# A change to a kernel

A Trainium2 kernel in raw Bass. Each change is traced through the code before it is run; then its result is given, and at the end why.

## The inputs

From the reference program:

~~~python
D_MODEL = 1024
BATCH = 1
SEQ = 256
DEPTH = 2
N_MIXERS = 2
N_CONV_LAYERS = (DEPTH + 1) // 2
N_POOL_LAYERS = DEPTH // 2
CONV_WIDTH = 3
POOL_WINDOWS = (2, 4, 8, 16)
N_POOL_GROUPS = len(POOL_WINDOWS)
POOL_GROUP_W = D_MODEL // N_POOL_GROUPS
N_KEYS = 128
N_EXPERTS = N_KEYS * N_KEYS
PEER_HEADS = 8
PEER_TOPK = 16
D_QUERY = 256
D_HALF = D_QUERY // 2
TOK_CHUNK = 128
N_MOD = 6
EPS = 1e-6
kernel_name = "hybrid_shortconv_pool_peer_adaln"
_drawn_inputs = setup_inputs
def setup_inputs(seed: int = 0) -> dict:
    key = jax.random.key(seed)
    ks = jax.random.split(key, 20)
    D = D_MODEL
    nrm = lambda k, shape, s: jax.random.normal(k, shape, jnp.float32) * s
    inv = D ** -0.5
    return {
        "x": nrm(ks[0], (BATCH, SEQ, D), 1.0),
        "c": nrm(ks[1], (BATCH, D), 1.0),
        "norm1_g": 1.0 + nrm(ks[2], (DEPTH, D), 0.05),
        "norm2_g": 1.0 + nrm(ks[3], (DEPTH, D), 0.05),
        "w_mod": nrm(ks[4], (DEPTH, D, N_MOD * D), 0.5 * inv),
        "b_mod": nrm(ks[5], (DEPTH, N_MOD * D), 0.02),
        "conv_w_in": nrm(ks[6], (N_CONV_LAYERS, D, 3 * D), inv),
        "conv_w": nrm(ks[7], (N_CONV_LAYERS, CONV_WIDTH, D), CONV_WIDTH ** -0.5),
        "conv_w_out": nrm(ks[8], (N_CONV_LAYERS, D, D), inv),
        "pool_w_in": nrm(ks[9], (N_POOL_LAYERS, D, D), inv),
        "pool_w_grp": nrm(ks[10], (N_POOL_LAYERS, N_POOL_GROUPS, POOL_GROUP_W, POOL_GROUP_W), POOL_GROUP_W ** -0.5),
        "pool_scale": 1.0 + nrm(ks[11], (N_POOL_LAYERS, D), 0.1),
        "pool_w_out": nrm(ks[12], (N_POOL_LAYERS, D, D), inv),
        "peer_w_q": nrm(ks[13], (DEPTH, D, PEER_HEADS * D_QUERY), inv),
        "peer_k1": nrm(ks[14], (DEPTH, N_KEYS, D_HALF), D_HALF ** -0.5),
        "peer_k2": nrm(ks[15], (DEPTH, N_KEYS, D_HALF), D_HALF ** -0.5),
        "peer_u": nrm(ks[16], (DEPTH, N_EXPERTS, D), inv),
        "peer_v": nrm(ks[17], (DEPTH, N_EXPERTS, D), 0.5),
        "final_g": 1.0 + nrm(ks[18], (D,), 0.05),
    }
def setup_inputs(seed=0):
    import zlib
    import numpy as np
    out = dict(_drawn_inputs(seed))
    spreads = {}
    factors = {}
    for name, (base, spread) in spreads.items():
        noise = np.random.default_rng([zlib.crc32(name.encode()), seed]).standard_normal(out[name].shape)
        drawn = base * np.exp(spread * noise) if base else spread * noise
        out[name] = __import__('jax').numpy.asarray(drawn.astype(out[name].dtype))
    for name, factor in factors.items():
        out[name] = (out[name] * factor).astype(out[name].dtype)
    return out
~~~

## The kernel

This version passes the check below. Parts that the changes do not touch are left out, as marked.

~~~python
from contextlib import ExitStack
import concourse.bass as bass
from concourse import mybir
F32 = mybir.dt.float32
F32R = mybir.dt.float32r
BF16 = mybir.dt.bfloat16
U32 = mybir.dt.uint32
ALU = mybir.AluOpType
ACT = mybir.ActivationFunctionType
AX_X = mybir.AxisListType.X
P = 128
D = 1024
DC = D // P
# ... lines 14 to 17 left out
MODS = 6
HEADS = 8
KEYS = 128
TOPK = 16
# ... lines 22 to 24 left out
AHEAD = 3
WINDOWS = (16, 8, 4, 2)
PAD = max(WINDOWS)
TAPS = 3
SET = 8
SETS = P // SET
# ... lines 31 to 33 left out
BANKS = 4
FOLDS = BANKS + KEYS - FIRST_SET
# ... lines 36 to 43 left out
C_BM = 40
C_CW = C_BM + LAYERS * MODS * DC
C_PS = C_CW + TAPS * DC
C_FG = C_PS + DC
C_IOTA = C_FG + DC
# ... lines 49 to 55 stand in the diff
    at, n = {}, 0
    for layer, runs in enumerate(STREAM):
        for name, tiles in runs:
            at[layer, name] = n
            n += tiles
    return at, n
class Steps:
    def __init__(self, eng, sem):
        self.eng, self.sem, self.n = eng, sem, 0
# ... lines 65 to 70 left out
    def link(self, ins):
        self.need(self.did(ins))
def program(nc, small, x_in, k_t, w_mod, conv_in, conv_out, query, up, down, pool_in, pool_group, pool_out,
            x_spill, out):
    AT, TILES = places()
    tiles_of = {("conv_in", 0): conv_in, ("conv_out", 0): conv_out, ("pool_in", 1): pool_in,
                ("pool_group", 1): pool_group, ("pool_out", 1): pool_out}
    for layer in range(LAYERS):
        for name, src in (("query", query), ("up", up), ("down", down)):
            tiles_of[name, layer] = src[layer]
    with ExitStack() as ctx:
        def sb(name, shape, dt):
            return ctx.enter_context(nc.sbuf_tensor(name, shape, dt))
        def sem(name):
            return ctx.enter_context(nc.semaphore(name))
        A = sb("acts", [P, KEYS * T], F32)
        raw = sb("raw", [P, RING, D], F32)
        high = [sb(f"high{s}", [P, DC, P], F32R) for s in range(RING)]
        low = [sb(f"low{s}", [P, DC, P], F32R) for s in range(RING)]
        mov = sb("mov", [P, DC, 2, T], F32R)
        mov_h, mov_l = mov[:, :, 0], mov[:, :, 1]
        sm = sb("sm", [P, SMALL], F32)
        mod = sb("mod", [P, MODS * DC], F32)
        gs = sb("gs", [P, DC], F32)
        cact = sb("cact", [P, DC], F32)
        ctmp = sb("ctmp", [P, DC], F32)
        ones = sb("ones", [P, P], F32)
# ... lines 98 to 120 left out
        macc = part(4096, MODS * D).rearrange("p (m n) -> p m n", m=MODS)
# ... lines 122 to 124 left out
        mhead = part(B0, 2 * DC * D).rearrange("p (m k n) -> p m k n", m=2, k=DC)
# ... lines 126 to 132 left out
        vp = part(B0, 2 * (T + 2)).rearrange("p (s t) -> p s t", s=2)
# ... lines 134 to 141 left out
        E = part(B0, TC * D).rearrange("p (tc n) -> p tc n", tc=TC)
        B1 = TURN * T
        Q = part(B1, 2 * HEADS * T).rearrange("p (n t) -> p n t", n=2 * HEADS)
        S = part(B1 + 4096, ROWS * 2 * KEYS)
# ... lines 146 to 157 left out
        nothing = hot2[:].rearrange("p a b c d -> p (a b c d)").bitcast(F32)
# ... lines 159 to 166 left out
        gp = psum("gp", 2)
        acc = psum("acc", 4)
        raw_full = [sem(f"raw_full{s}") for s in range(RING)]
        high_ready = sem("high_ready")
        low_ready = sem("low_ready")
# ... lines 172 to 178 left out
        mhead_in = [sem(f"mhead_in{n}") for n in range(len(HEAD))]
        mtile_in = [sem(f"mtile_in{n}") for n in range(2)]
        shift2_in = [sem(f"shift2_in{n}") for n in range(2)]
        shift2_used = sem("shift2_used")
        mtile_used = sem("mtile_used")
        next_in = [sem(f"next_in{n}") for n in range(NEXT)]
        next_used = sem("next_used")
# ... lines 186 to 191 stand in the diff
        const_ready = sem("const_ready")
        cexp = sem("cexp")
        x_ready = sem("x_ready")
        warmed = sem("warmed")
        sq_done, stat_done, sd_done = sem("sq_done"), sem("stat_done"), sem("sd_done")
# ... lines 197 to 216 left out
        GROUP = range(AT[1, "pool_group"], AT[1, "pool_group"] + 4)
        def tile_row(s):
            return raw[:, s]
        def taken_of(n, v):
            return v[:, 0:D // 2] if isinstance(n, int) and n in GROUP else v
        def flat(t):
            return t[:].rearrange("p a b -> p (a b)")
        def side(m):
            return acc[:, m % 4] if m % 4 < 2 else ps[:, m % 4 - 2]
        def turned_back(c):
            b = (ps, acc)[c // 4]
# ... lines 228 to 230 left out
        def _(sp):
            sp.sem_inc(mtile_used, 2)
            sp.sem_inc(next_used, NEXT)
            sp.dma_start(sm[:], small).then_inc(small_in, 16)
            def load(layer, name, j, s):
                n0 = AT[layer, name]
                static = isinstance(j, int)
                if not static or n0 + j >= RING:
                    sp.wait_ge(low_ready, j + (n0 - RING + 1))
                src = tiles_of[name, layer]
                src = src[j] if static else src[bass.ds(j, 1)].rearrange("a p n -> (a p) n")
                sp.dma_start(tile_row(s), src).then_inc(raw_full[s], 16)
            def load_mod(layer, m, k, t, slot):
# ... lines 244 to 261 stand in the diff
                    load(0, "conv_out", t - 24, t % RING)
                for u in range(2 * DC):
                    if behind[u] == t:
                        load_mod(0, *mods[u], u, u % 2)
                if t in shift2:
                    n = shift2[t]
                    sp.wait_ge(macc_done, 1)
                    if n >= 2:
                        sp.wait_ge(shift2_in[n % 2], (n // 2) * 16)
                    sp.dma_start(mhead[:, 1, n], w_mod[0, n * P:(n + 1) * P, 3 * D:4 * D]
                                 ).then_inc(shift2_in[n % 2], 16)
            def run(layer, name, tiles, first=0):
                with sp.Fori(0, tiles // RING) as i:
                    for s in range(RING):
                        load(layer, name, i * RING + (first + s), s)
            def clear(layer, at):
                cols = bass.ds(at, CHUNK) if not isinstance(at, int) else slice(at, at + CHUNK)
                sp.dma_start(rows[layer][:, cols], nothing).then_inc(zeroed[layer], 16)
            sp.wait_ge(const_ready, 5)
            for layer in range(LAYERS):
                if layer == 1:
                    run(1, "pool_in", 8)
                    for q in range(4):
                        sp.wait_ge(low_ready, GROUP[q] - RING + 1)
                        sp.dma_start(raw[:, q, 0:D // 2], pool_group[q][:, 0:D // 2]).then_inc(raw_full[q], 16)
                    run(1, "pool_out", 8)
                for j in range(16):
                    load(layer, "query", j, j % RING)
                    if j % 2:
                        k = j // 2
                        if layer == 0:
                            sp.wait_ge(shift2_used, k + 1)
                        else:
                            sp.wait_ge(z_ready, DC)
                        sp.dma_start(mhead[:, 1, k], w_mod[layer, k * P:(k + 1) * P, 5 * D:6 * D]
# ... lines 297 to 299 left out
                if layer == 0:
                    for j in range(8):
                        load(0, "up", j, j % RING)
                        clear(0, (8 + j) * CHUNK)
                    with sp.Fori(0, CHUNKS // 2) as i:
                        for s in range(RING):
                            load(0, "up", i * RING + (8 + s), s)
# ... lines 307 to 314 left out
                sp.wait_ge(wl_ready, (2 * layer + 1) * HALF)
                sp.wait_ge(spilled, 16 * (layer + 1))
                sp.dma_start(A[:, 0:DC * T], x_spill).then_inc(reloaded, 16)
                if layer == 1:
                    run(1, "down", HALF - RING, HALF + RING)
                else:
                    sp.dma_start(keys, k_t[1]).then_inc(keys_in, 16)
                    for j in range(HALF):
                        if j >= RING:
                            load(0, "down", HALF + j, j % RING)
                        if j % 8 < NEXT:
                            t = j // 8 * NEXT + j % 8
                            m, k = t // DC, t % DC
                            sp.wait_ge(next_used, t + 1)
                            sp.dma_start(ntile[:, j % 8], w_mod[1, k * P:(k + 1) * P, m * D:(m + 1) * D]
                                         ).then_inc(next_in[j % 8], 16)
            for n in range(4):
                sp.wait_ge(xr_done, 4 * DC + 2 * n + 2)
                sp.dma_start(out[:, 2 * n * T:(2 * n + 2) * T],
                             A[:, B0 + 2 * n * T:B0 + (2 * n + 2) * T]).then_inc(stored, 16)
            sp.wait_ge(stored, 4 * 16)
        @block.gpsimd
        def _(pool):
            nc.gpsimd.memset(ones[:], 1.0).then_inc(const_ready, 1)
            nc.gpsimd.memset(eps[:], EPS).then_inc(const_ready, 1)
            nc.gpsimd.memset(zeros[:], 0.0).then_inc(const_ready, 1)
            nc.gpsimd.memset(macc[:, 2:MODS].rearrange("p m n -> p (m n)"), 0.0).then_inc(const_ready, 1)
            nc.gpsimd.memset(nothing, 0.0).then_inc(const_ready, 1)
            def add_gates(layer, p):
# ... lines 344 to 346 left out
                for k in range(TOPK):
                    col = p * TOPK + k
                    nc.gpsimd.indirect_dma_start(
                        table[layer], bass.IndirectOffsetOnAxis(ap=DEST[:, col:col + 1], axis=0),
                        GT0[:, col:col + 1], None,
                        compute_op=ALU.add).then_inc(landed, 16)
# ... lines 353 to 359 left out
            for layer in range(LAYERS):
# ... lines 361 to 364 left out
                for s in range(WRING):
                    if s == 1:
                        pool.wait_ge(product, AT[layer, "down"] + RING)
# ... lines 368 to 372 left out
        def _(act):
            act.sem_inc(evac_act, 2)
            act.sem_inc(evac_dve, 2)
            def round_tile(n, s):
                act.wait_ge(product, n + 1)
                nc.scalar.activation(taken_of(n, flat(high[s])), taken_of(n, tile_row(s)), ACT.Copy
                                     ).then_inc(high_ready, 1)
            def arrived(k, s):
                act.wait_ge(raw_full[s], k * 16)
            def ahead(i, n0, s):
                t = s + AHEAD
                arrived(i + (n0 // RING + t // RING + 1), t % RING)
                round_tile(i * RING + (n0 + t), t % RING)
            def second_half(i, n, bank_, to):
                act.wait_ge(product, i * RING + (n + 1 + RING))
                nc.scalar.activation(to, bank_[:, T:2 * T], ACT.Copy).then_inc(half_out, 1)
# ... lines 389 to 395 left out
            def norm(k):
                if k == 0:
                    act.wait_ge(x_in_s, 16)
                    for c in range(DC):
                        square(c)
                elif k % 2:
                    act.dma_start(x_spill, flat2(X)).then_inc(spilled, 16)
                act.wait_ge(stat_done, k + 1)
                nc.scalar.activation(sd, gp[:, 0, 0:TC], ACT.Sqrt, bias=eps[:, 0:1],
# ... lines 405 to 420 stand in the diff
                for c in range(DC):
                    act.wait_ge(*free(c))
                    act.wait_ge(*ready(c))
                    nc.scalar.activation(mov_h[:, c], Z[:, c], ACT.Copy).then_inc(mh_done, 1)
            def only_round(n0, tiles):
# ... lines 426 to 428 left out
            def conv_in_rounds(n0):
                for t in range(3 * DC - 1):
                    ahead(t // RING, n0, t % RING)
                    if t % 3 == 0:
                        act.wait_ge(evac_dve, 2 + t)
                        act.wait_ge(product, n0 + t + 1 + RING)
                        nc.scalar.activation(cs[:, t // 3 % 2], ps[:, t % 2, 0:T], ACT.Copy).then_inc(evac_dve, 1)
# ... lines 436 to 446 left out
            nc.scalar.activation(ctmp[:], sm[:, C_C:C_C + DC], ACT.Exp, scale=-1.0).then_inc(cexp, 1)
            act.wait_ge(const_ready, 2)
            load_table(ACT.Sqrt)
            for layer in range(LAYERS):
                norm_k = 2 * layer
                norm(norm_k)
                if layer == 0:
                    conv_in_rounds(AT[0, "conv_in"])
                    round_and_square(AT[0, "conv_out"], 24)
                else:
                    n0 = AT[1, "pool_in"]
                    for j in range(8):
                        ahead(j // RING, n0, j % RING)
                        act.wait_ge(product, n0 + j + 1 + RING)
                        nc.scalar.activation(UP[:, j, PAD:PAD + T], ps[:, j % 2, 0:T], ACT.Copy).then_inc(evac_dve, 1)
                    split_z(lambda c: (product, AT[1, "pool_group"] + RING), lambda c: (z_ready, c + 1))
                    n0 = AT[1, "pool_group"]
                    for j in range(4):
                        ahead(0, n0, j)
                        act.wait_ge(product, n0 + j + 1 + RING)
                        for c in range(2 * j, 2 * j + 2):
                            nc.scalar.activation(mov_h[:, c], side(j)[:, (c % 2) * T:(c % 2 + 1) * T], ACT.Copy,
                                                 scale=sm[:, C_PS + c:C_PS + c + 1]).then_inc(mh_done, 1)
# ... lines 470 to 515 left out
                k0 = layer * FOLDS + BANKS
                def place(i, s):
                    return A[:, bass.ds(i * (RING * T) + (FIRST_SET + s) * T, T)]
                def gelu_sum(i, s):
                    act.wait_ge(folded, i * RING + (k0 + s + 1))
# ... lines 521 to 530 left out
                def last_gelu(j):
                    act.wait_ge(folded, k0 + j - FIRST_SET + 1)
                    h = A[:, j * T:(j + 1) * T]
                    nc.scalar.activation(h, h, ACT.Gelu).then_inc(evac_act, 1)
                def weight(g, s, group):
                    act.wait_ge(weighed, group + (layer * GROUPS + 1))
                    nc.scalar.activation(mov_h[:, s], A[:, bass.ds(g * T, T)] if not isinstance(g, int)
                                         else A[:, g * T:(g + 1) * T], ACT.Copy).then_inc(wh_ready, 1)
# ... lines 539 to 573 left out
                def evac(b):
                    act.wait_ge(acc_done, 3 * layer + b + 1)
                    nc.scalar.activation(E[:, b % 2, (b // 2) * 512:(b // 2 + 1) * 512], acc[:, b, :], ACT.Copy
                                         ).then_inc(acc_out_act, 1)
                def squares(c0):
                    for c in range(c0, c0 + DC // 2):
# ... lines 580 to 590 left out
            norm(4)
        @block.vector
        def _(dve):
            steps = Steps(dve, step)
            did, need, link = steps.did, steps.need, steps.link
            def turn(v, n):
                return v.rearrange("p (r n) -> p r n", n=n)
            def rest_of(n):
                if n < TILES:
                    dve.wait_ge(high_ready, n + 1)
                    w = taken_of(n, flat(high[n % RING])).bitcast(F32)
                    nc.vector.tensor_tensor(taken_of(n, flat(low[n % RING])), taken_of(n, tile_row(n % RING)),
                                            w, ALU.subtract).then_inc(low_ready, 1)
            def slot(n):
                rest_of(n + AHEAD)
            dve.wait_ge(cexp, 1)
            link(nc.vector.tensor_scalar(ctmp[:], ctmp[:], 1.0, None, ALU.add))
            link(nc.vector.reciprocal(ctmp[:], ctmp[:]))
            link(nc.vector.tensor_tensor(cact[:], ctmp[:], sm[:, C_C:C_C + DC], ALU.mult))
            link(nc.vector.tensor_tensor(own, eye, sm[:, C_IOTA:C_IOTA + KEYS], ALU.mult))
            link(nc.vector.tensor_reduce(tok[:], own, AX_X, ALU.add))
            link(nc.vector.tensor_copy(twice, sm[:, C_IOTA:C_IOTA + KEYS].unsqueeze(2).broadcast_to([P, KEYS, 2])))
            link(nc.vector.tensor_copy(iota, twice))
            link(nc.vector.tensor_reduce(same32[:, 0:32], eye.rearrange("p (r i) -> p i r", i=32), AX_X, ALU.add))
            nc.vector.tensor_copy(same32[:, 32:P].rearrange("p (r i) -> p r i", i=32),
                                  same32[:, 0:32].unsqueeze(1).broadcast_to([P, 3, 32])).then_inc(same_ready, 1)
            def add_mod(m, tile, k, first):
                c = cact[:, k:k + 1]
# ... lines 619 to 635 stand in the diff
                    nc.vector.tensor_tensor(mod[:, a:b], gp[:, 1, a:b], sm[:, bm + a:bm + b],
                                            ALU.add).then_inc(mod_taken, 4)
                else:
                    for r in range(4):
                        q = slice(32 * r, 32 * r + 32)
                        got = gp[q, 1, 4 * a:4 * b].rearrange("p (n four) -> p n four", four=4)[:, :, r]
                        nc.vector.tensor_tensor(mod[q, a:b], got, sm[q, bm + a:bm + b], ALU.add
                                                ).then_inc(mod_taken, 1)
                dve.wait_ge(mod_taken, 4 * sums[0])
# ... lines 645 to 654 stand in the diff
                link(nc.vector.reciprocal(rstd, sd))
                for tc in range(TC):
# ... lines 657 to 664 stand in the diff
                    link(nc.vector.scalar_tensor_tensor(gs[:], scale, 1.0, sm[:, g0:g0 + DC], ALU.add, ALU.mult))
                    weight = gs[:]
                else:
                    weight = sm[:, C_FG:C_FG + DC]
                if k == 2:
                    rest_of(AT[1, "pool_in"] + 1)
                dve.wait_ge(spread_done, k + 1)
                if k < 4:
                    shift = mod[:, (3 * (k % 2)) * DC:(3 * (k % 2) + 1) * DC]
                def scaled(c):
                    dst = xr[:, c] if k < 4 else A[:, B0 + c * T:B0 + (c + 1) * T]
                    nc.vector.scalar_tensor_tensor(dst, X[:, c], weight[:, c:c + 1], gp[:, 0, T:2 * T], ALU.mult,
                                                   ALU.mult).then_inc(xr_done, 1)
                def rest(c):
                    moved[0] += 1
                    dve.wait_ge(mh_done, moved[0])
# ... lines 681 to 700 stand in the diff
                    moved[0] += 1
                    dve.wait_ge(mh_done, moved[0])
                    nc.vector.tensor_tensor(mov_l[:, c], Z[:, c], mov_h[:, c].bitcast(F32),
                                            ALU.subtract).then_inc(ml_done, 1)
            def bank(n0, j):
# ... lines 706 to 708 left out
            def use_mtile(m, k, t, slot_):
                dve.wait_ge(mtile_in[slot_], t)
                add_mod(m, mtile[:, slot_], k, False).then_inc(mtile_used, 1)
            def shift2(c):
# ... lines 713 to 715 left out
                add_mod(3, mhead[:, 1, c], c, c == 0).then_inc(shift2_used, 1)
            def residual(n0, layer):
                t0 = layer * (DC - 2)
                def add_squares(c):
# ... lines 720 to 722 left out
                    nc.vector.tensor_tensor(total, sq[:, 0] if c == 1 else total, sq[:, c],
                                            ALU.add).then_inc(total_done, 1)
                for c in range(DC):
# ... lines 726 to 730 left out
                    if layer == 0 and c == 0:
                        finish_mod(0, 2, 3)
# ... lines 733 to 736 left out
                    nc.vector.scalar_tensor_tensor(X[:, c], ps[:, c % 2, 0:T], mod[:, 2 * DC + c:2 * DC + c + 1],
                                                   X[:, c], ALU.mult, ALU.add).then_inc(evac_dve, 1)
# ... lines 739 to 742 left out
            def retrieval(layer, n0):
# ... lines 744 to 750 left out
                def index(p, r, side):
                    a = ((2 * p + r) * 2 + side) * TOPK
                    return IDX[:, a:a + TOPK]
# ... lines 754 to 756 left out
                def numbers(p):
# ... lines 758 to 794 left out
                    one = slice(p * TOPK, (p + 1) * TOPK)
# ... lines 796 to 801 left out
                    nc.vector.scalar_tensor_tensor(DEST[:, one], PLACE, float(P),
                                                   tok[:].broadcast_to([P, TOPK]),
                                                   ALU.mult, ALU.add).then_inc(picked, 1)
# ... lines 805 to 878 left out
                dve.sem_inc(pick_done, 1)
                while tile[0] < FIRST_SET:
                    beside()
                dve.sem_inc(folded, BANKS - 2)
                for n in (1, 0):
                    dve.wait_ge(evac_act, 2 + layer * (16 + KEYS) + 16 + FIRST_SET - n)
                    dve.sem_inc(folded, 1)
# ... lines 886 to 889 left out
                nc.vector.tensor_copy(idx1[:], gp[:, 0, 0:P]).then_inc(turned_out, 1)
                nc.vector.tensor_copy(idx2[:], gp[:, 0, P:2 * P]).then_inc(turned_out, 1)
                full = gp[:, 1, 0:P].rearrange("p (h two) -> p h two", two=2)
                rest = gate_rest.rearrange("p (h two) -> p h two", two=2)
                link(nc.vector.tensor_copy(gate[:, :, 0], full))
                nc.vector.tensor_tensor(rest, full, gate[:, :, 0], ALU.subtract).then_inc(turned_out, 1)
                dve.wait_ge(turned_out, 3 * (layer + 1))
                link(nc.vector.tensor_copy(gate[:, :, 1], rest))
                link(nc.vector.tensor_tensor(rest, rest, gate[:, :, 1], ALU.subtract))
                link(nc.vector.tensor_copy(gate[:, :, 2], rest))
            def hots(half, k):
# ... lines 901 to 912 left out
                nc.vector.tensor_tensor(
                    hot1[:, u].rearrange("p h n e two -> p (h n) e two"),
                    eq.unsqueeze(2).broadcast_to([P, PAIRS, PARTS, HALF, 2]).rearrange("p h n e two -> p h n (e two)"),
                    parts.unsqueeze(2).broadcast_to([P, PAIRS * PARTS, HALF, 2]), ALU.mult).then_inc(hot1_ready, 1)
            def weigh(layer, half, k):
# ... lines 918 to 921 left out
                g = gp[:, u, :].rearrange("p (t g) -> p g t", t=SET)
                nc.vector.tensor_tensor(a, a, g, ALU.mult).then_inc(weighted, 1)
            def weigh_first(layer, q):
                dve.wait_ge(wt_in[q % WRING], 16 * (layer * (GROUPS // WRING) + q // WRING + 1))
                a = A[:, WTILES * q * T:WTILES * (q + 1) * T].rearrange("p (g t) -> p g t", t=T)[:, :, 0:P]
                nc.vector.tensor_tensor(a, a, wt[q % WRING].rearrange("p (g t) -> p g t", t=P),
                                        ALU.mult).then_inc(weighed, 1)
            halves = [0]
            def fold(bank_, at):
                halves[0] += 1
                dve.wait_ge(half_out, halves[0])
                return nc.vector.tensor_tensor(A[:, at:at + T], bank_[:, 0:T], A[:, at:at + T], ALU.add)
            def two_sets(half, k):
                for n in range(2):
                    weigh(layer, half, k + n)
                for n in range(2, 4):
                    if k + n < SETS:
# ... lines 939 to 945 stand in the diff
                        q = j % 2
                        w = [sm[:, C_CW + k * DC + j:C_CW + k * DC + j + 1] for k in range(TAPS)]
                        slot(n0 + 3 * j)
                        use_mtile(2, j, (j + 1) * 16, 0)
# ... lines 950 to 954 left out
                        nc.vector.tensor_tensor(vp[:, q, 2:2 + T], p, cs[:, q], ALU.mult).then_inc(evac_dve, 1)
                        dve.wait_ge(evac_dve, 2 + 3 * j + 2)
                        link(nc.vector.tensor_scalar(cv[:, 0], vp[:, q, 0:T], w[0], None, ALU.mult))
                        link(nc.vector.scalar_tensor_tensor(cv[:, 1], vp[:, q, 1:1 + T], w[1], cv[:, 0],
                                                            ALU.mult, ALU.add))
                        three = did(nc.vector.scalar_tensor_tensor(cv[:, 2], vp[:, q, 2:2 + T], w[2], cv[:, 1],
                                                                   ALU.mult, ALU.add))
# ... lines 962 to 967 left out
                        nc.vector.tensor_tensor(Z[:, j], ps[:, (3 * j + 2) % 2, 0:T], cv[:, 2],
                                                ALU.mult).then_inc(evac_dve, 1)
# ... lines 970 to 979 left out
                    residual(AT[0, "conv_out"], 0)
                    norm(1)
                else:
                    norm(2)
                    n0 = AT[1, "pool_in"]
                    link(nc.vector.memset(UP[:, :, 0:PAD], 0.0))
                    def window(g, w):
# ... lines 987 to 989 left out
                        while span < w:
                            dst = spare[0]
                            lo = 2 * span - 1
                            link(nc.vector.tensor_tensor(dst[:, :, lo:end], src[:, :, lo:end],
                                                         src[:, :, lo - span:end - span], ALU.add))
# ... lines 995 to 1012 left out
                    for j in range(4):
                        moved[0] += 2
                        dve.wait_ge(mh_done, moved[0])
                        for c in range(2 * j, 2 * j + 2):
                            nc.vector.scalar_tensor_tensor(
                                mov_l[:, c], side(j)[:, (c % 2) * T:(c % 2 + 1) * T], sm[:, C_PS + c:C_PS + c + 1],
                                mov_h[:, c].bitcast(F32), ALU.mult, ALU.subtract).then_inc(ml_done, 1)
                        dve.wait_ge(ml_done, moved[0])
                        dve.sem_inc(evac_dve, 1)
# ... lines 1022 to 1027 left out
                for j in range(16):
# ... lines 1029 to 1033 left out
                    if j % 2:
# ... lines 1035 to 1038 left out
                        add_mod(5, mhead[:, 1, k], k, k == 0).then_inc(gate2_used, 1)
# ... lines 1040 to 1083 left out
                for g in range(AHEAD):
                    low_weight(HALF + g)
                for j in range(HALF - AHEAD):
                    slot(n0 + HALF + j)
                    low_weight(HALF + j + AHEAD)
                    i, q = j // 8, j % 8
                    if layer == 0 and q < NEXT:
# ... lines 1091 to 1098 left out
                        add_mod(m, ntile[:, q], k, k == 0).then_inc(next_used, 1)
# ... lines 1100 to 1102 left out
                def evac(b):
                    nc.vector.tensor_copy(E[:, b % 2, (b // 2) * 512:(b // 2 + 1) * 512], acc[:, b, :]
                                          ).then_inc(acc_out_dve, 1)
                def add_to_x(c0):
                    for c in range(c0, c0 + DC // 2):
                        if c % 2 == 0:
                            dve.wait_ge(back, (layer * DC + c) // 2 + 1)
                        nc.vector.scalar_tensor_tensor(X[:, c], turned_back(c),
                                                       mod[:, 5 * DC + c:5 * DC + c + 1], X[:, c],
                                                       ALU.mult, ALU.add).then_inc(x_ready, 1)
                dve.wait_ge(acc_done, 3 * layer + 2)
                evac(1)
                if layer == 0:
                    finish_mod(1, 0, NEXT)
                dve.wait_ge(reloaded, 16 * (layer + 1))
                add_to_x(0)
                for c in range(1, DC // 2):
# ... lines 1120 to 1122 left out
                    nc.vector.tensor_tensor(total, sq[:, 0] if c == 1 else total, sq[:, c],
                                            ALU.add).then_inc(half_done, 1)
# ... lines 1125 to 1127 left out
                slot(n0 + KEYS - 3)
                dve.wait_ge(x_ready, DC * (layer + 1))
            norm(4)
        @block.tensor
        def _(pe):
# ... lines 1133 to 1148 stand in the diff
                sums[0] += 1
                quartered[0] += m1 - m0
                pe.wait_ge(quarters_done, quartered[0])
                n = D // 32
                nc.tensor.matmul(gp[:, 1, m0 * n:m1 * n], same32[:],
                                 msum[:, m0:m1].rearrange("p m n -> p (m n)"),
                                 start=True, stop=True).then_inc(msum_done, 1)
            def keep_warm(n):
                for _ in range(n):
                    nc.tensor.matmul(acc[:, 3, 0:P], zeros[:], zeros[:], start=True, stop=True)
            def token_sums(src, first, last):
                for tc in range(TC):
                    ins = nc.tensor.matmul(gp[:, 0, tc:tc + 1], src[:, tc * P:(tc + 1) * P], ones[:, 0:1],
                                           start=(first and tc == 0), stop=last, skip_group_check=True)
                if last:
                    ins.then_inc(stat_done, 1)
            def square_sums(k, c0, c1):
                for c in range(c0, c1):
# ... lines 1167 to 1172 left out
            def spread(k):
                for tc in range(TC):
                    pe.wait_ge(diag_done, TC * k + tc + 1)
                    ins = nc.tensor.matmul(gp[:, 0, T + tc * P:T + (tc + 1) * P], ones[:], diag[:, tc],
                                           start=True, stop=True)
                ins.then_inc(spread_done, 1)
            moved = [0]
            def moving(c):
                pe.wait_ge(ml_done, moved[0] * DC + c + 1)
            def first_two(layer, name, evac, evac0):
                late = name == "conv_in"
                pe.wait_ge(low_ready, AT[layer, name] + (1 if late else 2))
                pe.wait_ge(evac, evac0 + 2)
                def one(s, w, m, c, first, last):
                    return nc.tensor.matmul(ps[:, s, 0:T], w[s][:, c], m[:, c], start=first, stop=last)
                for c in range(DC):
                    pe.wait_ge(mh_done, moved[0] * DC + c + 1)
                    for s in range(2):
                        one(s, high, mov_h, c, c == 0, False)
                        if s == 0 or not late:
                            one(s, low, mov_h, c, False, False)
                if late:
                    pe.wait_ge(low_ready, AT[layer, name] + 2)
                    for c in range(DC):
                        one(1, low, mov_h, c, False, False)
                lag = DC // 2
                for c in range(DC + lag):
                    if c < DC:
                        moving(c)
                        ins = one(0, high, mov_l, c, False, c == DC - 1)
                        if c == DC - 1:
                            ins.then_inc(product, 1)
                    if c >= lag:
                        ins = one(1, high, mov_l, c - lag, False, c - lag == DC - 1)
                ins.then_inc(product, 1)
            def three(dst, s, c, mv, first, last, skip=False):
                for n, (w, m) in enumerate(((high, mov_h), (high, mov_l), (low, mov_h))):
                    ins = nc.tensor.matmul(dst, w[s][:, c], m[:, mv], start=(first and n == 0),
                                           stop=(last and n == 2), skip_group_check=skip)
                return ins
            def side_by_side(b, s, freeing=False):
                for c in range(DC if freeing else 0):
                    nc.tensor.matmul(b, high[s][:, c], flat(mov[:, c]), start=(c == 0),
                                     stop=(c == DC - 1), skip_group_check=True)
                    ins = nc.tensor.matmul(b[:, 0:T], low[s][:, c], mov_h[:, c], start=False,
                                           stop=(c == DC - 1), skip_group_check=True)
# ... lines 1219 to 1222 left out
                for c in range(DC):
                    nc.tensor.matmul(b, high[s][:, c], flat(mov[:, c]), start=(c == 0),
                                     stop=(c == DC - 1), skip_group_check=True)
                for c in range(DC):
                    ins = nc.tensor.matmul(b[:, 0:T], low[s][:, c], mov_h[:, c], start=False,
                                           stop=(c == DC - 1), skip_group_check=True)
                return ins
            def project(layer, name, i, s, evac, evac0, last=False):
                pe.wait_ge(low_ready, i * RING + (AT[layer, name] + s + 1))
# ... lines 1232 to 1240 left out
                if last:
                    pe.wait_ge(freed, (layer + 1) * DC)
                    pe.sem_inc(product, 1)
                else:
                    ins.then_inc(product, 1)
            def run(layer, name, tiles, evac, evac0, behind_norm=False):
# ... lines 1247 to 1254 left out
                            project(layer, name, i, RING + s, evac, evac0)
                for s in range(tiles - RING, tiles):
                    project(layer, name, 0, s, evac, evac0, name == "conv_in" and s == tiles - 1)
                if name != "query":
                    moved[0] += 1
# ... lines 1260 to 1276 stand in the diff
                        if j == 0:
                            pe.wait_ge(same_ready, 1)
                            add_quarters(2, 3)
                    moved[0] += 1
                    total_sums(1)
                    add_quarters(3, 5)
                else:
                    pe.wait_ge(evac_act, 2 + out_act)
                    run(1, "pool_in", 8, evac_dve, 32, True)
                    for s in range(RING):
                        pe.wait_ge(low_ready, AT[1, "pool_group"] + s + 1)
# ... lines 1288 to 1298 left out
                keep_warm(12)
                spread(2 * layer + 1)
                keep_warm(13)
                run(layer, "query", 16, evac_act, out_act, True)
                n0 = AT[layer, "up"]
                def up_tile(i, first, s, per=RING):
                    pe.wait_ge(low_ready, i * per + (n0 + first + s + 1))
# ... lines 1306 to 1309 left out
                def scores(n):
# ... lines 1311 to 1313 left out
                    elif n == 1:
                        pe.wait_ge(mod_taken, 4 * sums[0])
                    else:
                        pe.wait_ge(score_out, 8 * layer + n - 1)
                    for q in range(4):
                        tc, hs = q // 2, 2 * n + q % 2
                        ins = nc.tensor.matmul(gp[:, n % 2, q * P:(q + 1) * P], Q[:, hs, tc * P:(tc + 1) * P],
                                               keys[:, hs % 2], start=True, stop=True)
                    ins.then_inc(score_done, 1)
                def scatter(half, i, k, per=0):
                    k0 = (2 * layer + half) * SETS
                    u = k % 2
                    pe.wait_ge(hot1_ready, i * per + (k0 + k + 1))
# ... lines 1327 to 1349 left out
                def late_tile(i, s, freeing=False):
                    pe.wait_ge(low_ready, i * 12 + (n0 + FIRST_SET + s + 1))
# ... lines 1352 to 1366 left out
                for half in range(2):
# ... lines 1368 to 1378 left out
                    def arrived(i, s, per=RING):
                        pe.wait_ge(low_ready, i * per + (n0 + half * HALF + s + 1))
                        pe.wait_ge(wl_ready, i * per + (layer * KEYS + half * HALF + s + 1))
# ... lines 1382 to 1405 left out
                def turn_back(c0):
                    pe.wait_ge(acc_out_act, 2 * layer + c0 // 4 + 1)
                    pe.wait_ge(acc_out_dve, 2 * layer + c0 // 4 + 1)
# ... lines 1409 to 1427 left out
def kernel(**inputs):
# ... lines 1429 to 1439 left out
    pool_in = tiles(a["pool_w_in"][0]).reshape(groups, -1, P, D)[::-1].reshape(DC, P, D)
# ... lines 1441 to 1446 left out
        np.broadcast_to(np.arange(P, dtype=np.float32), (P, P)), np.eye(P, dtype=np.float32),
        np.broadcast_to(counts, (P, counts.size))], axis=1)
# ... lines 1449 to 1455 left out
        "conv_in": tiles(a["conv_w_in"][0])[order],
# ... lines 1457 to 1475 left out
~~~

## The check

Each version is built for the chip and then run in the instruction-level simulator with its race detector on. The run must end, and the outputs must be finite and agree with the reference within bounds. A version can fail by a data race, a semaphore race, a deadlock, NaN or inf, wrong values, a read of memory that it has not written, or a refusal by the build. The simulator fills memory that was never written with NaN and refuses most reads of bytes that still belong to an earlier tile.

## Change 1, to the kernel above

~~~diff
--- before.py
+++ after.py
@@ -49,7 +49,8 @@
 C_EYE = C_IOTA + P
 C_CNT = C_EYE + P
 SMALL = C_CNT + len(WINDOWS) * PAD
-HEAD = [(1, 0, 1), (1, 1, 1), (1, 2, 2), (1, 4, 2), (1, 6, 2), (0, 0, 2), (0, 2, 2), (0, 4, 2), (0, 6, 1), (0, 7, 1)]
+HEAD = [(m, k) for m in (1, 0) for k in range(DC)]
+RAW_K = (1, 3, 5)
 STREAM = [[("conv_in", 24), ("conv_out", 8), ("query", 16), ("up", KEYS), ("down", KEYS)],
           [("pool_in", 8), ("pool_group", 4), ("pool_out", 8), ("query", 16), ("up", KEYS), ("down", KEYS)]]
 def places():
@@ -186,6 +187,7 @@
         gate2_in = [sem(f"gate2_in{n}") for n in range(DC)]
         gate2_used = sem("gate2_used")
         macc_done = sem("macc_done")
+        shift_half = sem("shift_half")
         msum_done = sem("msum_done")
         quarters_done, same_ready = sem("quarters_done"), sem("same_ready")
         mod_taken = sem("mod_taken")
@@ -244,18 +246,15 @@
                 sp.wait_ge(mtile_used, t + 1)
                 sp.dma_start(mtile[:, slot], w_mod[layer, k * P:(k + 1) * P, m * D:(m + 1) * D]
                              ).then_inc(mtile_in[slot], 16)
-            for n, (m, k, ks) in enumerate(HEAD):
+            for n, (m, k) in enumerate(HEAD):
                 if n == 2:
                     sp.dma_start(A[:, 0:DC * T], x_in).then_inc(x_in_s, 16)
-                if n == len(HEAD) - 2:
-                    load(0, "conv_in", 0, 0)
-                sp.dma_start(mhead[:, m, k:k + ks],
-                             w_mod[0, k * P:(k + ks) * P, m * D:(m + 1) * D].rearrange("(k p) n -> p k n", p=P)
+                sp.dma_start(mhead[:, m, k], w_mod[0, k * P:(k + 1) * P, m * D:(m + 1) * D]
                              ).then_inc(mhead_in[n], 16)
             mods = [(m, k) for k in range(DC) for m in (2, 4)]
             behind = [3 + 3 * (u // 2) + 2 * (u % 2) for u in range(2 * DC)]
             shift2 = {10: 0, 18: 1, 24: 2, 25: 3, 27: 4, 28: 5, 30: 6, 31: 7}
-            for t in range(1, 32):
+            for t in range(32):
                 if t < 24:
                     load(0, "conv_in", t, t % RING)
                 elif t < 32:
@@ -405,16 +404,22 @@
                                      scale=1.0 / D).then_inc(sd_done, 1)
                 if k == 4:
                     return
+                def first_tile(n):
+                    arrived(1, n)
+                    nc.scalar.activation(flat(high[n]), tile_row(n), ACT.Copy).then_inc(high_ready, 1)
                 if k == 0:
-                    for n in range(AHEAD):
-                        arrived(1, n)
-                        nc.scalar.activation(flat(high[n]), tile_row(n), ACT.Copy).then_inc(high_ready, 1)
+                    first_tile(0)
                 shift = mod[:, (3 * (k % 2)) * DC:(3 * (k % 2) + 1) * DC]
-                act.wait_ge(mod_taken, 4 * (2, 4, 6, 6)[k])
+                act.wait_ge(mod_taken, 6 if k == 0 else 4 * (2, 4, 6, 6)[k])
                 for c in range(DC):
+                    if k == 0 and c == DC // 2:
+                        first_tile(1)
+                        act.wait_ge(mod_taken, 8)
                     act.wait_ge(xr_done, DC * k + c + 1)
                     nc.scalar.activation(mov_h[:, c], xr[:, c], ACT.Identity,
                                          bias=shift[:, c:c + 1]).then_inc(mh_done, 1)
+                if k == 0:
+                    first_tile(2)
             def flat2(v):
                 return v.rearrange("p c t -> p (c t)")
             def split_z(free, ready):
@@ -619,17 +624,20 @@
                 if first:
                     return nc.vector.tensor_scalar(macc[:, m], tile, c, None, ALU.mult)
                 return nc.vector.scalar_tensor_tensor(macc[:, m], tile, c, macc[:, m], ALU.mult, ALU.add)
-            def head_mod(m):
-                for n, (block_, k0, ks) in enumerate(HEAD):
-                    if block_ == m:
-                        dve.wait_ge(mhead_in[n], 16)
-                        for k in range(k0, k0 + ks):
-                            link(add_mod(m, mhead[:, m, k], k, k == 0))
-                dve.sem_inc(macc_done, 1)
+            def head_block(m, k, n0=0, n1=D):
+                dve.wait_ge(mhead_in[HEAD.index((m, k))], 16)
+                v, c, to = mhead[:, m, k, n0:n1], cact[:, k:k + 1], macc[:, m, n0:n1]
+                if k == 0:
+                    return nc.vector.tensor_scalar(to, v, c, None, ALU.mult)
+                return nc.vector.scalar_tensor_tensor(to, v, c, to, ALU.mult, ALU.add)
+            def finish_shift(c0, c1):
+                dve.wait_ge(shift_half, c0 // (DC // 2) + 1)
+                nc.vector.tensor_tensor(mod[:, c0:c1], acc[:, 0, c0:c1], sm[:, C_BM + c0:C_BM + c1],
+                                        ALU.add).then_inc(mod_taken, 2)
             sums = [0]
             def finish_mod(layer, m0, m1):
                 sums[0] += 1
-                dve.wait_ge(msum_done, sums[0])
+                dve.wait_ge(msum_done, sums[0] - (sums[0] > 2))
                 a, b = m0 * DC, m1 * DC
                 bm = C_BM + layer * MODS * DC
                 if sums[0] <= 2:
@@ -645,10 +653,12 @@
             def quarters(m):
                 nc.vector.tensor_reduce(msum[:, m], macc[:, m].rearrange("p (j i) -> p j i", i=32), AX_X, ALU.add,
                                         apply_transpose=True).then_inc(quarters_done, 1)
-            def norm(k, shift_last=None):
+            def norm(k):
                 g0 = (C_N1, C_N2)[k % 2] + (k // 2) * DC
                 if k == 0:
-                    head_mod(1)
+                    for n in range(DC - 1):
+                        link(head_block(1, n))
+                    head_block(1, DC - 1).then_inc(macc_done, 1)
                 if k == 1:
                     finish_mod(0, 3, 5)
                 dve.wait_ge(sd_done, k + 1)
@@ -657,8 +667,7 @@
                     nc.vector.tensor_scalar(diag[:, tc], eye, rstd[:, tc:tc + 1], None, ALU.mult
                                             ).then_inc(diag_done, 1)
                 if k == 0:
-                    head_mod(0)
-                    link(nc.vector.memset(vp[:, :, 0:TAPS - 1], 0.0))
+                    link(head_block(0, 0))
                     finish_mod(0, 1, 2)
                 if k < 4:
                     scale = mod[:, (3 * (k % 2) + 1) * DC:(3 * (k % 2) + 2) * DC]
@@ -681,20 +690,37 @@
                     nc.vector.scalar_tensor_tensor(mov_l[:, c], xr[:, c], shift[:, c:c + 1],
                                                    mov_h[:, c].bitcast(F32), ALU.add,
                                                    ALU.subtract).then_inc(ml_done, 1)
-                for c in range(DC):
-                    if k == 0 and c == 2:
-                        rest_of(0)
-                        shift_last()
-                    scaled(c)
                 if k == 0:
-                    rest_of(1)
-                if k == 2:
-                    rest_of(AT[1, "pool_in"] + 2)
-                if k < 4:
+                    link(head_block(0, 2))
+                    scaled(0)
+                    scaled(1)
+                    link(head_block(0, 4))
+                    for c in range(2, 6):
+                        scaled(c)
+                    link(head_block(0, 6))
+                    for h in range(2):
+                        head_block(0, 7, h * D // 2, (h + 1) * D // 2).then_inc(macc_done, 1)
+                    scaled(6)
+                    scaled(7)
+                    finish_shift(0, DC // 2)
+                    finish_shift(DC // 2, DC)
+                    sums[0] += 1
+                    rest_of(0)
+                    dve.wait_ge(mod_taken, 8)
                     for c in range(DC):
                         rest(c)
-                if k == 0:
+                        if c == 1:
+                            rest_of(1)
+                    link(nc.vector.memset(vp[:, :, 0:TAPS - 1], 0.0))
                     rest_of(2)
+                else:
+                    for c in range(DC):
+                        scaled(c)
+                    if k == 2:
+                        rest_of(AT[1, "pool_in"] + 2)
+                    if k < 4:
+                        for c in range(DC):
+                            rest(c)
             moved = [0]
             def split_z(c0=0, c1=DC):
                 for c in range(c0, c1):
@@ -939,7 +965,7 @@
                         hots(half, k + n)
             for layer in range(LAYERS):
                 if layer == 0:
-                    norm(0, lambda: finish_mod(0, 0, 1))
+                    norm(0)
                     n0 = AT[0, "conv_in"]
                     dve.wait_ge(const_ready, 4)
                     for j in range(DC):
@@ -1133,16 +1159,22 @@
             pe.sem_inc(product, RING)
             pe.wait_ge(const_ready, 3)
             sums = [0]
-            def mod_products(m, c0=0, c1=DC):
+            def sum_scale():
+                sums[0] += 1
+                for c in range(DC):
+                    ins = nc.tensor.matmul(gp[:, 1, DC + c:DC + c + 1], macc[:, 1, c * P:(c + 1) * P],
+                                           ones[:, 0:1], start=True, stop=True)
+                ins.then_inc(msum_done, 1)
+            def raw_shift(k):
+                pe.wait_ge(mhead_in[HEAD.index((0, k))], 16)
+                for c in range(DC):
+                    nc.tensor.matmul(acc[:, 0, c:c + 1], mhead[:, 0, k, c * P:(c + 1) * P], cact[:, k:k + 1],
+                                     start=(k == RAW_K[0] and c == 0), stop=False, skip_group_check=True)
+            def sum_shift(c0, c1):
                 for c in range(c0, c1):
-                    ins = nc.tensor.matmul(gp[:, 1, m * DC + c:m * DC + c + 1], macc[:, m, c * P:(c + 1) * P],
-                                           ones[:, 0:1], start=True, stop=True)
-                return ins
-            def sum_mod(m):
-                if sums[0]:
-                    pe.wait_ge(mod_taken, 4 * sums[0])
-                sums[0] += 1
-                mod_products(m).then_inc(msum_done, 1)
+                    ins = nc.tensor.matmul(acc[:, 0, c:c + 1], macc[:, 0, c * P:(c + 1) * P], ones[:, 0:1],
+                                           start=False, stop=True, skip_group_check=True)
+                ins.then_inc(shift_half, 1)
             quartered = [0]
             def add_quarters(m0, m1):
                 pe.wait_ge(mod_taken, 4 * sums[0])
@@ -1260,17 +1292,23 @@
             for layer in range(LAYERS):
                 out_act = layer * (16 + KEYS)
                 if layer == 0:
+                    keep_warm(80)
                     square_sums(0, 0, DC)
+                    keep_warm(40)
                     pe.wait_ge(macc_done, 1)
-                    sum_mod(1)
+                    sum_scale()
                 spread(2 * layer)
                 if layer == 1:
                     keep_warm(13)
                 if layer == 0:
-                    keep_warm(80)
-                    pe.wait_ge(macc_done, 2)
-                    sum_mod(0)
-                    keep_warm(20)
+                    for k in RAW_K:
+                        raw_shift(k)
+                    keep_warm(6)
+                    for h in range(2):
+                        pe.wait_ge(macc_done, 2 + h)
+                        sum_shift(h * DC // 2, (h + 1) * DC // 2)
+                    sums[0] += 1
+                    keep_warm(6)
                     run(0, "conv_in", 24, evac_dve, 0, True)
                     for j in range(DC):
                         project(0, "conv_out", j // RING, j % RING, evac_dve, 24)
~~~

### Trace

1. Hunks in order.
- `HEAD` becomes 16 (m, k) pairs, m=1 first; `RAW_K = (1, 3, 5)` is new. `mhead_in` grows from 10 to 16 semaphores.
- New semaphore `shift_half`.
- SP: one DMA per `mhead[:, m, k]`; conv_in tile 0 moves into `for t in range(32)`.
- ACT: `first_tile(0/1/2)` is spread over norm 0; `mod_taken` is awaited at 6 and then 8.
- DVE: `head_block` and `finish_shift` (reads `acc[:, 0, c0:c1]`, PSUM bank acc 0), and an adjusted `msum_done` target.
- DVE `norm(0)`: k = 0, 2, 4, 6, 7 of the shift, `scaled`, `rest` and the `vp` memset are reordered; `macc_done` is raised three times.
- The call of `norm(0)` loses its argument.
- PE: `sum_scale`, `raw_shift`, `sum_shift` replace `sum_mod`; the shift sums go to `acc[:, 0, 0:8]`.
- PE sequence: `keep_warm` counts, three `raw_shift`, two `sum_shift`.

2. SP loads. `mhead[:, m, k]` is [128, 1024], as is the `w_mod[0, k*P.., m*D..]` slice. `HEAD.index((1,0))`=0, `(1,7)`=7, `(0,0)`=8, `(0,7)`=15; each semaphore receives one 16. Tile t=0 loads slot 0; `behind[0]`=3 and the first `shift2` key is 10, so t=0 adds nothing else. The GROUP loop uses four slots, which fits RING = 4: tile 4 waits `low_ready` 1, raised by `rest_of(0)`. All head loads precede that wait, so SP cannot starve the head.

3. `mhead[:, 1]` is overwritten by `shift2` after `sp.wait_ge(macc_done, 1)`. That increment now sits on `head_block(1, DC - 1)` itself. Blocks 0 to 6 are linked before it, so all eight reads have completed. Closed.

4. Who writes `cact` before PE reads it in `raw_shift`? DVE writes it through `link`, then runs head 1, then raises `macc_done` to 1, which PE awaited before `sum_scale`. Each raw block is awaited by `pe.wait_ge(mhead_in[HEAD.index((0, k))], 16)`. Closed.

5. Does `vp` overwrite raw blocks? `vp` starts at B0 and spans 2 × 258 = 516 floats, inside `mhead[:, 0, 0]` (1024 floats). Only the linked DVE `head_block(0, 0)` reads that block. The memset comes before `rest_of(2)`, and later full `vp` writes follow `product` waits. The definitions of `xr` and `cs` are left out, so their addresses cannot be tested. ACT's first `cs` write waits for a conv_in `product`, issued on PE after the raw matmuls, and the Trainium skill's TensorE page states that MATMULs complete in program order.

6. Is the shift arithmetic complete? DVE covers k=0, 2, 4, 6 in full and 7 in two halves of 512; PE covers 1, 3, 5. `sum_shift(0,4)` contracts columns 0..511, `sum_shift(4,8)` columns 512..1023. Every k is counted once.

7. Do the accumulation bits hold? Only k=1, c=0 has `start`. By the Trainium skill's PSUM page it clears the bits of the whole bank, so c=1..7 overwrite, k=3 and 5 add, and the `start=False` sums add. `keep_warm` clears bank 3 only. `spread` writes `gp`. Closed.

8. Counters. `mod_taken`: 4 from `finish_mod(0,1,2)`, then 2 + 2, giving 8 = 4 × 2. `add_quarters` with `sums`=2 awaits 8. The next `finish_mod` has `sums`=3 and awaits `msum_done` 2: one from `sum_scale`, one from `add_quarters`. All `mod_taken` increments are from DVE. `macc_done` runs 1, 2, 3, also all from DVE. No semaphore race appears.

9. Deadlock? ACT does `first_tile(0)`, awaits 6, rounds c=0..3, does `first_tile(1)`, awaits 8, rounds c=4..7, then does `first_tile(2)`. DVE finishes both shifts before `rest_of(0)`; `rest(0)` and `rest(1)` need `mh_done` 1 and 2; `rest_of(1)` needs `high_ready` 2, available after ACT's c=3; `rest_of(2)` comes last. PE awaits `low_ready` 1, then `mh_done` 1..8, then `low_ready` 2. PE's `shift_half` depends on `macc_done` alone, which precedes DVE's wait. No cycle.

10. SBUF accesses in `mod`: ACT reads `mod[:, 0:4]` after 6 while DVE may write `mod[:, 4:8]`; the bytes are disjoint. `mov_l` follows `dve.wait_ge(mod_taken, 8)`. `gs` reads the scale after `mod_taken` 4. Closed.

11. PSUM bank acc 0. PE: `pe.wait_ge(macc_done, 2 + h)` then `sum_shift(h * DC // 2, ...)`. For h=0 it writes columns 0..3 and raises `shift_half` to 1. For h=1 it waits only for `macc_done` 3 and writes columns 4..7 of the same 2 KiB bank, on all 128 partitions. DVE: after both `head_block(0, 7, ...)` halves and `scaled(6)`, `scaled(7)`, `finish_shift(0, 4)` waits `shift_half` 1 and reads `acc[:, 0, 0:4]`.

12. Does anything order that read against the h=1 writes? The read waits only for the h=0 increment. PE's h=1 wait is met by a DVE instruction before the read, and PE never waits for `mod_taken` 6. So neither comes first: `finish_shift(0, 4)` may run while PE writes columns 4..7. The bytes differ, yet the Trainium skill's PSUM page says a TensorE write and a VectorE read in one bank × quadrant collide even at disjoint columns, and gives the rule to guard by bank.

13. Could timing keep them apart? After `macc_done` 3, DVE still has two 256-column `scaled` operations, while PE has four fp32 matmuls of one column each. That delay may cover the PE work, but it is no semaphore edge. The removed `sum_mod` had `pe.wait_ge(mod_taken, 4 * sums[0])` before reusing its bank; no such line stands between the two halves here. `finish_shift(4, 8)` waits `shift_half` 2 and is safe, as PE's next listed target is bank 3.

14. Other places. `norm(1)`, `norm(2)` and `norm(4)` keep their order in the `else` branch. `finish_shift` has one PSUM and one SBUF tensor input, which is legal, and writes SBUF. The growth is seven semaphores; the full list is partly left out.

15. Weighing. Values, counters, accumulation bits and progress close. The one open fault is the unordered same-bank pair: the DVE read of `acc[:, 0, 0:4]` against the PE write of `acc[:, 0, 4:8]`. It depends on the race check judging banks by ordering, or on the two meeting in time; otherwise the version would pass. The forecast is a data race in the form of a PSUM bank conflict, with a substantial chance of a pass.

Verdict before the run: it fails with a data race (chance of passing: 42 in 100).

### Result

The version failed with a data race.

~~~text
PsumBankConflict: PSUM bank conflict (core 0): DVE READ(acc) and the earlier PE WRITE(acc) both use PSUM bank 4, partitions 0-31, and nothing orders them: the earlier instruction is PE instruction #184 and engine DVE is only synchronized with PE instructions through #180.
Prior Instruction I-8813 :  PE Matmult out=[dt.float32@acc_set+7:[[2048, 128], [1, 1]]] in=[dt.float32@ones_set:[[128, 128], [1, 1]], dt.float32@acts_set+4992:[[32768, 128], [1, 128]]] start_tensor_calc=False stop_tensor_calc=True tile_size=(128, 128) tile_position=(0, 0)  update:S[shift_half]++1
Current Instruction I-4259 : DVE TensorTensor out=[dt.float32@mod_set:[[48, 128], [1, 4]]] in=[dt.float32@acc_set:[[2048, 128], [1, 4]], dt.float32@sm_set+40:[[496, 128], [1, 4]]] op=AluOpType.add  update:S[mod_taken]+=2
~~~

## Trying a fix

Steps 11 and 12 found this: the DVE TensorTensor is `finish_shift(0, DC // 2)`, counted only through PE #180; PE #184 is the last matmul of the second `sum_shift`, at column 7. Making the first read await `shift_half` 2 needs no new PE stall.

~~~diff
--- before.py
+++ after.py
@@ -632,5 +632,5 @@
                 return nc.vector.scalar_tensor_tensor(to, v, c, to, ALU.mult, ALU.add)
             def finish_shift(c0, c1):
-                dve.wait_ge(shift_half, c0 // (DC // 2) + 1)
+                dve.wait_ge(shift_half, 2)
                 nc.vector.tensor_tensor(mod[:, c0:c1], acc[:, 0, c0:c1], sm[:, C_BM + c0:C_BM + c1],
                                         ALU.add).then_inc(mod_taken, 2)
~~~

Both reads of `acc[:, 0]` now come after the last matmul of `sum_shift`, whose increment makes the count 2; PE's next listed target is bank 3 of `acc`. PE reaches that count on `macc_done` 3, which DVE raises before the wait, so no cycle arises. The counts of `mod_taken` stay 6 and 8. The remaining risk is a hidden fault after this point, such as an overlap with the left-out `cs` or numbers out of bounds. Chance of passing: 86 in 100.

The patched version read memory that it had not written, or went out of bounds.

~~~text
RuntimeError: Attempt to read data for sbuf tensor high1 (id: 9) accessed memory that's uninitialized
~~~

### A second try, on top of the first

The bank conflict no longer shows; a fault that it hid does. The message names `high1`, but no instruction. `rest_of(1)` awaits `high_ready` 2, yet `first_two`, with `late` true, awaits `low_ready` 1 and then `mh_done` 1 before `one(s, high, mov_h, c, c == 0, False)` reads `high[1]` at c=0. Before the change, ACT wrote all three first tiles ahead of its first `mh_done`, so that count covered `high[1]`. The change puts `first_tile(1)` behind c=0 to 3, that is, after `mh_done` 4. Step 9 checked progress there, not this read. PE needs a wait for the second `high_ready`. A wait in `first_two` keeps the changed order of ACT; later uses of `high[1]`, `low[1]` and tile 2 have `low_ready` waits.

~~~diff
--- before.py
+++ after.py
@@ -1216,4 +1216,6 @@
                 pe.wait_ge(low_ready, AT[layer, name] + (1 if late else 2))
                 pe.wait_ge(evac, evac0 + 2)
+                if late:
+                    pe.wait_ge(high_ready, AT[layer, name] + 2)
                 def one(s, w, m, c, first, last):
                     return nc.tensor.matmul(ps[:, s, 0:T], w[s][:, c], m[:, c], start=first, stop=last)
~~~

`AT[0, "conv_in"]` is 0, so PE awaits `high_ready` 2, the increment of `first_tile(1)` itself. ACT gets there on `mod_taken` 6, `xr_done` 4 and the load of tile 1, none of which needs a conv_in product, so no cycle arises. Later increments come from ACT too, in order, so the count is sound. A further hidden fault remains possible in the left-out layout of `cs` and `xr`, or in the values, which no run has yet compared. Chance of passing: 84 in 100.

The patched version passed the check.

The first try ran the `shift_half` wait alone: the bank conflict was no longer reported and the read of `high1` was. The `high_ready` wait was run only together with it, and the patched version was not run on a chip. They cure both faults. Given up: ACT's first four roundings now follow all shift sums, and the first products into `ps[:, 0]`, which need no weights but `high[0]` and `low[0]`, also wait for tile 1. The second cause takes it as given that `run` calls `first_two` for "conv_in"; that call is left out.

## Why change 1 failed

The PSUM page's rule decides the first fault: engines are kept apart by bank × quadrant. Before, `sum_mod` raised `msum_done` only after a block's eight columns. For the second, a count covers only what its engine finished or had awaited before raising it; ACT's order had made `mh_done` vouch for tile 1. A chip would be harmed if the accesses meet, or if PE reads `high[1]` early; not run.

The trace in hindsight. The forecast was right, and by the reported cause. Steps 11 and 12 decided it, and step 13 rightly declined to let timing stand for order.

Step 15 is wrong that the bank pair was the one open fault and that the version would otherwise pass: with the pair ordered, the next run failed on `high1`. Step 9 listed the very waits that allow this, `low_ready` 1 and then `mh_done` 1, but used them only to look for a cycle, not to ask which tiles PE reads behind them.

One clause of step 9 is too narrow as well: `shift_half` does not depend on `macc_done` alone, since PE first passes the `diag_done` waits in `spread` and the three `mhead_in` waits in `raw_shift`. The forecast of the first try has the same gap. DVE raises the first before its own wait and SP's head loads raise the others, so there is still no cycle.

The first result settles step 15's doubt: the check judges the bank pair by ordering, and disjoint columns do not excuse it. Whether the two overlap on a chip stays open. The patched version's pass reports no overlap from `xr` and `cs`, whose addresses step 5 left untested, and no lack of semaphores, whose list step 14 saw only in part.

To carry over. When a PSUM result is split so that one engine reads the first part while TensorE still produces the second, check that the parts lie in different banks (or quadrants) or that a semaphore orders the read against the later writes; disjoint columns are not enough. When a producer's write is moved behind an increment, recheck every reader that relied on that count, not only whether the waits still end.
